# A change to a kernel

A Trainium2 kernel in Tile. Each change is traced through the code before it is run; then its result is given, and at the end why.

## The inputs

From the reference program:

~~~python
D_MODEL = 1024
BATCH = 1
SEQ = 1024
DEPTH = 2
CTX_LEN = 256
GRID_W = 64
CHUNK = 64
EPS = 1e-6
MLSTM_HEAD_DIM = 128
MLSTM_WIDTH = D_MODEL // 2
MLSTM_HEADS = MLSTM_WIDTH // MLSTM_HEAD_DIM
S5_WIDTH = D_MODEL - MLSTM_WIDTH
S5_GROUP = 16
S5_GROUPS = S5_WIDTH // S5_GROUP
S5_STATE = 64
GDN_HEAD_DIM = 128
GDN_WIDTH = D_MODEL
GDN_HEADS = GDN_WIDTH // GDN_HEAD_DIM
FFN_HIDDEN = ((8 * D_MODEL + 3 * 256 - 1) // (3 * 256)) * 256
EVEN_IN = 4 * MLSTM_WIDTH + 4 * MLSTM_HEADS + S5_WIDTH
ODD_IN = 4 * GDN_WIDTH + 4 * GDN_HEADS
kernel_name = "hybrid_mlstm_s5_gdn_prefix_dit"
~~~

The reference program's inputs, by name, type and shape:

~~~text
x: float32 [1, 1024, 1024]
c: float32 [1, 1024]
ctx: float32 [1, 256, 1024]
c_ctx: float32 [1024]
ada_w: float32 [2, 1024, 6144]
ada_b: float32 [2, 6144]
norm1_w: float32 [2, 1024]
norm2_w: float32 [2, 1024]
ffn_w1: float32 [2, 1024, 2816]
ffn_w3: float32 [2, 1024, 2816]
ffn_w2: float32 [2, 2816, 1024]
final_norm_w: float32 [1024]
ev_w_in: float32 [1, 1024, 2576]
ev_i_bias: float32 [1, 2, 4]
ev_f_bias: float32 [1, 2, 4]
ev_head_norm_w: float32 [1, 512]
ev_lam_re: float32 [1, 2, 32, 64]
ev_lam_im: float32 [1, 2, 32, 64]
ev_log_dt: float32 [1, 2, 32]
ev_b_re: float32 [1, 2, 32, 64, 16]
ev_b_im: float32 [1, 2, 32, 64, 16]
ev_c_re: float32 [1, 2, 32, 16, 64]
ev_c_im: float32 [1, 2, 32, 16, 64]
ev_d: float32 [1, 512]
ev_w_glu: float32 [1, 512, 1024]
ev_w_out: float32 [1, 1024, 1024]
od_w_in: float32 [1, 1024, 4128]
od_conv_w: float32 [1, 3, 3, 1, 3072]
od_a_log: float32 [1, 2, 8]
od_dt_bias: float32 [1, 2, 8]
od_head_norm_w: float32 [1, 1024]
od_w_out: float32 [1, 1024, 1024]
~~~

## The kernel

This version passes the check below. Parts that the changes do not touch are left out, as marked.

~~~python
from contextlib import ExitStack
import concourse.bass as bass
import concourse.tile as tile
from concourse import mybir
F32 = mybir.dt.float32
F32R = mybir.dt.float32r
BF16 = mybir.dt.bfloat16
I32 = mybir.dt.int32
AF = mybir.ActivationFunctionType
ALU = mybir.AluOpType
AX = mybir.AxisListType
PSUM = bass.MemoryType.PSUM
DRAM = bass.MemoryType.DRAM
P = 128
D = 1024
KB = D // P
NCTX = 256
NLAT = 1024
T = NCTX + NLAT
NCH = T // P
CHUNKS = [(0, 256), (256, 512), (768, 512)]
EPS = 1e-6
BIG = -1.0e30
# ... lines 24 to 30 stand in the diff
    def __init__(self, tc, ins, out, dumps=None, stop=None):
        self.tc = tc
        self.nc = tc.nc
        self.ins = ins
        self.out = out
        self.dumps = dumps or {}
        self.stop = stop
    def dump(self, name, ap):
        if name in self.dumps:
            self.nc.sync.dma_start(out=self.dumps[name], in_=ap)
    def pool(self, name, bufs=1, space=None, st=None, other=False):
        if other:
            self.tc.swap_default_side()
            try:
                return self.pool(name, bufs, space, st)
            finally:
                self.tc.swap_default_side()
        kw = {} if space is None else {"space": space}
        if space is not DRAM:
            kw["reuse_waits"] = "tile"
        return (st or self.ctx).enter_context(self.tc.tile_pool(name=name, bufs=bufs, **kw))
# ... lines 52 to 60 left out
        self.ones = c.tile([P, P], F32, name="ones")
        nc.vector.memset(self.ones, 1.0)
    def rsqrt(self, out, v, pool, shape, iters=3):
        nc = self.nc
        t = pool.tile(shape, I32, name="rs_i")
        nc.vector.tensor_scalar(out=t, in0=v.bitcast(I32), scalar1=1, scalar2=None,
                                op0=ALU.logical_shift_right)
        nc.vector.tensor_scalar(out=out.bitcast(I32), in0=t, scalar1=-1.0, scalar2=float(0x5F3759DF),
                                op0=ALU.mult, op1=ALU.add)
        a = pool.tile(shape, F32, name="rs_a")
        for _ in range(iters):
# ... lines 72 to 90 stand in the diff
        mm = self.nc.tensor.matmul
        mm(ps, lh, rh, start=first, stop=False)
        mm(ps, lh, rl, start=False, stop=False)
        mm(ps, ll, rh, start=False, stop=last)
    def dense(self, w, rhs, kb, n, c0=0, order=None, mid=0):
        ps = self.psd.tile([P, 512], F32, name="pd")
        for j, k in enumerate(order or range(kb)):
            if mid and j == kb // 2:
                self.pull(mid)
            self.mm3(ps[:, :n], (w[0][:, k, c0:c0 + P], w[1][:, k, c0:c0 + P]), rhs(k), j == 0, j == kb - 1)
        return ps[:, :n]
    def cond_prepare(self):
        nc, ins = self.nc, self.ins
        with self.tc.tile_pool(name="cp", bufs=1) as cp:
# ... lines 105 to 108 left out
            nc.scalar.activation(out=th, in_=rows, func=AF.Tanh, scale=0.5)
            nc.vector.scalar_tensor_tensor(out=th, in0=th, scalar=1.0, in1=rows, op0=ALU.add, op1=ALU.mult)
            ps = self.psm.tile([P, 512], F32, name="c_ps", tag="pm")
# ... lines 112 to 117 left out
            for i in range(2):
                br = cp.tile([48, P], F32, name=f"b_rows{i}")
                nc.sync.dma_start(out=br, in_=ins["ada_b"][i].rearrange("(k p) -> k p", p=P))
                pb = self.psm.tile([P, 512], F32, name="b_ps", tag="pm")
# ... lines 122 to 129 left out
            pn = self.psm.tile([P, 512], F32, name="n_ps", tag="pm")
# ... lines 131 to 133 left out
            self.hnw = self.const.tile([P, 4], F32, name="hnw")
            nc.vector.tensor_scalar(out=self.hnw, in0=self.ncols[:, 32:36], scalar1=0.5, scalar2=None, op0=ALU.mult)
# ... lines 136 to 140 left out
    def cond_steps(self, i, m):
        nc = self.nc
        w = self.ins["ada_w"][i]
        ps = self.psm.tile([P, 512], F32, name="a_ps", tag="pm")
        for k in range(KB):
            raw = self.araw.tile([P, D], F32, name="a_raw")
            nc.sync.dma_start(out=raw, in_=w[k * P:(k + 1) * P, m * D:(m + 1) * D])
            for j in range(4):
                nc.tensor.matmul(ps[32 * j:32 * j + 32, :256], self.svec[:, k], raw[:, j * 256:(j + 1) * 256],
# ... lines 150 to 154 left out
        pt = self.psm.tile([P, 512], F32, name="a_pt", tag="pm")
# ... lines 156 to 170 left out
    def norm_rstd(self, ssum_cols, n, scale=1.0 / D):
        nc = self.nc
        v = self.small.tile([P, 16], F32, name="nv")
        nc.vector.tensor_scalar(out=v[:, :n], in0=ssum_cols, scalar1=scale, scalar2=EPS, op0=ALU.mult, op1=ALU.add)
# ... lines 175 to 182 left out
    def norm_feed(self, key, b, x, first=0, last=KB - 1):
        nc = self.nc
        n = x.shape[-1]
        if b == first:
# ... lines 187 to 197 left out
    def norm_sums(self, key, n):
        ps = self.psm.tile([P, 512], F32, name="ns_ps", tag="pm")
        for j in range(n // P):
            for k, t in enumerate(self.sums[key]):
                self.nc.tensor.matmul(ps[:, j:j + 1], t[:, j * P:(j + 1) * P], self.ones[:, 0:1], start=(k == 0), stop=(k == 1))
        return ps[:, :n // P]
    def acts(self, ci):
        n = CHUNKS[ci][1]
        return tuple(self.hy.tile([P, KB, n], F32R, name=f"h{p}{ci}") for p in "hl")
    def norm_part(self, i, s, ci, o, n, hs, rstd=None):
        nc = self.nc
        if rstd is None:
# ... lines 210 to 212 left out
        rb = self.psm.tile([P, 512], F32, name="nb_ps", tag="pm")[:, :n]
# ... lines 214 to 217 left out
        def low(b, tmp):
            nc.vector.scalar_tensor_tensor(out=hl[:, b], in0=tmp, scalar=self.mod[:, i, 24 * s + b, v:v + 1],
                                           in1=hh[:, b].bitcast(F32), op0=ALU.add, op1=ALU.subtract)
        last = None
        for b in range(KB):
# ... lines 223 to 226 left out
            if last is not None:
# ... lines 228 to 232 left out
    def pull(self, n=1):
        for _ in range(n):
            if next(self.side, self_end) is self_end:
# ... lines 236 to 240 left out
    def in_order(self):
        e = mybir.EngineType
        return self.tc.manual_schedule(engines={e.PE, e.Activation, e.DVE, e.Pool})
    def run(self):
        with ExitStack() as ctx:
# ... lines 246 to 248 left out
            self.psd = self.pool("psd", 4, PSUM)
            self.psm = self.pool("psm", 4, PSUM)
            self.wraw = self.pool("wraw", 2)
            self.wsp = self.pool("wsp", 2)
            self.w_lo_engine = self.nc.gpsimd
# ... lines 254 to 256 left out
    def load_x(self):
# ... lines 258 to 260 left out
        for ci, (t0, n) in enumerate(CHUNKS):
            xt = self.xp.tile([P, KB, n], F32, name=f"x{ci}")
            self.x.append(xt)
            src = self.ins["ctx"][0] if ci == 0 else self.ins["x"][0]
            r0 = 0 if ci == 0 else t0 - NCTX
            for j in range(n // P):
                raw = self.araw.tile([P, D], F32, name="a_raw")
                nc.sync.dma_start(out=raw, in_=src[r0 + j * P:r0 + (j + 1) * P, :])
                sq = self.araw.tile([P, D], BF16, name="xsq", bufs=1)
                ti = t0 // P + j
                nc.scalar.activation(out=sq, in_=raw, func=AF.Square, accum_out=self.ssq[:, ti:ti + 1])
# ... lines 272 to 326 left out
    def mlstm_gate_rows(self, hs, gp):
        nc, ins = self.nc, self.ins
        w_in = ins["ev_w_in"][0]
        raw = gp.tile([P, KB, 16], F32, name="wg_raw")
        nc.sync.dma_start(out=raw, in_=w_in[:, 2048:2064].rearrange("(k p) n -> p k n", p=P))
        hi, lo = (self.wsp.tile([P, KB * P], F32R, name=f"w_{x}").rearrange("p (k n) -> p k n", n=P) for x in ("hi", "lo"))
# ... lines 333 to 345 left out
        for ci, (t0, n) in enumerate(CHUNKS):
# ... lines 347 to 349 left out
    def mlstm_gates(self, gk):
# ... lines 351 to 353 left out
        gp = self.pool("mgt", 1, st=tmp)
        gt = gp.tile([P, NCH, 4, 4], F32, name="gtok")
        for c0 in range(0, NCH, 4):
# ... lines 357 to 397 left out
        for c0 in range(0, NCH, 4):
# ... lines 399 to 430 left out
        for c0 in range(0, NCH, 8):
# ... lines 432 to 438 left out
        psm = self.psm.tile([P, 512], F32, name="g_psm", tag="pm")
# ... lines 440 to 477 left out
        for c0, k in ((0, 4), (6, 4), (4, 2)):
# ... lines 479 to 504 left out
        h, c0, k = g
# ... lines 506 to 510 left out
        nc.scalar.copy(out=sst[:, :k * P], in_=pst[:, :k * P])
# ... lines 512 to 529 left out
        h, c0, k = g
# ... lines 531 to 567 left out
        h, c0, k = g
# ... lines 569 to 603 left out
    def take(gen, n):
        for _ in range(n):
            if next(gen, self_end) is self_end:
                return
            yield
    def run_pieces(self, *streams):
        with self.tc.manual_schedule(engines={mybir.EngineType.PE}):
            for _ in self.merge(streams):
                pass
# ... lines 613 to 622 left out
    def s5_poles(self, keep):
        nc, ins = self.nc, self.ins
# ... lines 625 to 630 left out
        with ExitStack() as s1:
# ... lines 632 to 651 left out
            kf, rr, po = new("kf"), new("rr"), new("po")
# ... lines 653 to 760 left out
        self.s5 = (pr, pi, npi, bb, ct)
    def s5_in_matrices(self, st):
# ... lines 763 to 765 left out
        for r in range(2):
            for a0 in range(0, 16, 4):
# ... lines 768 to 780 left out
                for a in range(0, 4, 2):
                    wt = p.tile([P, 2, 2, P], F32, name="s5_wt", bufs=2)
                    pb = self.psm.tile([P, 512], F32, name="s5_pb", tag="pm")
                    for i in range(4):
                        nc.tensor.transpose(pb[:, i * P:(i + 1) * P], w[i % 2][:, a + i // 2].rearrange("p q s -> p (q s)"), self.ident)
                    nc.scalar.copy(out=wt.rearrange("p a i n -> p (a i n)"), in_=pb)
                    nc.sync.dma_start(out=self.wb_dr[a0 + a:a0 + a + 2, :, r].rearrange("a p i n -> p a i n"), in_=wt)
                    yield
    def s5_out_matrices(self):
        nc = self.nc
        V = nc.vector
        pr, pi, npi, bb, ct = self.s5
        with ExitStack() as s1:
# ... lines 794 to 802 left out
            for q in range(4):
                kt = p.tile([P, 240], F32, name="s5_kt", bufs=2)
                for r in range(2):
# ... lines 806 to 813 left out
                    for ri, (b0, b1) in enumerate(((pr, npi), (npi, pr))):
# ... lines 815 to 817 left out
                        ett(o, x1, o, ALU.add if ri == 0 else ALU.subtract)
# ... lines 819 to 822 left out
                    pk = self.psm.tile([P, 512], F32, name="s5_pk", tag="pm")
# ... lines 824 to 830 left out
                    else:
                        V.tensor_copy(kt[:, 0:112], pk[:, 0:112])
                        mid = kt[:, 112:128]
                        V.tensor_tensor(out=mid, in0=mid, in1=pk[:, 112:128], op=ALU.add)
                        V.scalar_tensor_tensor(out=mid, in0=eye, scalar=self.ncols[:, 36 + q:37 + q], in1=mid, op0=ALU.mult, op1=ALU.add)
                        nc.sync.dma_start(out=tv[:, q], in_=bass.AP(kt.tensor, kt.offset, [kt.ap[0], [16, 8], [1, P]]))
                    yield
    def s5_inputs(self, hs, mp):
# ... lines 839 to 841 left out
        for ub in range(4):
            w = self.load_w(w_in, 0, KB, 2064 + ub * P)
            for ci, (t0, n) in enumerate(CHUNKS):
                ps = self.dense(w, lambda k: (hs[ci][0][:, k], hs[ci][1][:, k]), KB, n)
                ut = mp.tile([P, 512], F32, name="mp_t")[:, :n].rearrange("p (s c) -> p s c", s=8)
                nc.scalar.copy(out=ut[:, ::-1], in_=ps.rearrange("p (c s) -> p s c", s=8))
                nc.sync.dma_start(out=self.u_dr[ub * P:(ub + 1) * P, :, t0 // 8:(t0 + n) // 8], in_=ut)
# ... lines 849 to 853 left out
    def s5_states(self, sp, tp):
        nc, C = self.nc, self.C5
# ... lines 856 to 858 left out
        s5l = ExitStack()
        ld = self.pool("s5l", 2, st=s5l)
        for a in range(16):
# ... lines 862 to 864 left out
            wb = ld.tile([P, 2, 2, P], F32, name="s5_wb")
            nc.sync.dma_start(out=wb, in_=self.wb_dr[a])
            for r in range(2):
                ps = self.psm.tile([P, 512], F32, name="s5_ps", tag="pm")
                for ri in range(2):
                    for j in range(2):
                        nc.tensor.matmul(ps[64 * j:64 * j + 64, ri * C:(ri + 1) * C], wb[:, r, ri, 64 * j:64 * j + 64], u[:, j],
                                         start=True, stop=True)
                src = ps[:, :2 * C].rearrange("p (i c) -> p i c", i=2)
                if r == 0:
                    nc.scalar.copy(out=bst[:, :, a, 0, 1:1 + C], in_=src)
                else:
                    nc.scalar.copy(out=bst[:, :, a, 1, 0:32], in_=src[:, :, 0:32])
                    nc.scalar.copy(out=bst[:, :, a, 1, 33:33 + C - 32], in_=src[:, :, 32:C])
                yield
        s5l.close()
# ... lines 881 to 884 left out
        for i in range(1, C):
# ... lines 886 to 898 left out
    def s5_outputs(self, st):
        nc, C, bst = self.nc, self.C5, self.bst
        self.y_dr = self.dr.tile([8, 32, 16, C], F32, name="y5_dr")
        zl = self.pool("s5y", 2, st=st, other=True)
        for a in range(16):
# ... lines 904 to 911 left out
            ps = self.psd.tile([P, 512], F32, name="s5_py", tag="pd")
            for j in range(2):
                o = ps[:, j * C:(j + 1) * C]
# ... lines 915 to 917 left out
                mm(o, w[:, 0], bst[:, j, a, 0, 0:C], start=False, stop=False)
                mm(o[:, 0:32], w[:, 1], bst[:, j, a, 1, 1:33], start=False, stop=False)
                mm(o[:, 32:C], w[:, 1], bst[:, j, a, 1, 34:162], start=False, stop=True)
            n = 2 * C
            y = ps[:, :n]
            g1 = zl.tile([P, 2 * C], F32, name="s5_g1")
# ... lines 924 to 926 left out
            nc.scalar.activation(out=g1, in_=g1, func=AF.Tanh, scale=0.7978845608028654)
            nc.vector.scalar_tensor_tensor(out=g1, in0=g1, scalar=1.0, in1=y, op0=ALU.add, op1=ALU.mult)
            for j in range(2):
                nc.sync.dma_start(out=self.y_dr[:, 2 * a + j], in_=g1[:, j * C:(j + 1) * C])
            yield
    def entry(self):
# ... lines 933 to 935 left out
        hs = []
        nc = self.nc
        for ci, (t0, n) in enumerate(CHUNKS):
            rstd = self.norm_rstd(self.ssq[:, t0 // P:(t0 + n) // P], n // P)
            hs.append(self.acts(ci))
            for _ in self.norm_part(0, 0, ci, 0, n, hs[ci], rstd):
                pass
            nc.sync.dma_start(out=self.x_dr[:, :, t0:t0 + n].rearrange("k p t -> p k t"), in_=self.x[ci])
        return hs
    def mlstm_project(self, hs, mp):
        nc = self.nc
        w_in = self.ins["ev_w_in"][0]
        self.p_dr = self.dr.tile([16, P, T], F32, name="p_dr")
        for h in range(4):
            for i, (f, sc) in ((1, (AF.Copy, 128.0 ** -0.5)), (2, (AF.Copy, 1.0)), (0, (AF.Copy, 1.0)), (3, (AF.Tanh, 0.5))):
                w = self.load_w(w_in, 0, KB, i * 512 + h * P)
                for ci, (t0, n) in enumerate(CHUNKS):
                    ps = self.dense(w, lambda k: (hs[ci][0][:, k], hs[ci][1][:, k]), KB, n)
                    t = mp.tile([P, 512], F32, name="mp_t")[:, :n]
                    nc.scalar.activation(out=t, in_=ps, func=f, scale=sc)
                    nc.sync.dma_start(out=self.p_dr[4 * h + i, :, t0:t0 + n], in_=t)
                    yield
# ... lines 958 to 965 stand in the diff
            raw = gq.tile([P, 4, C], F32, name="glu_raw")
            nc.sync.dma_start(out=raw, in_=self.y_dr[t].rearrange("(k g) q c -> (g q) k c", k=4))
            o = slice(t * C, (t + 1) * C)
            nc.scalar.activation(out=yh[:, :, o], in_=raw, func=AF.Copy, scale=0.5)
# ... lines 970 to 1023 stand in the diff
        for ci in chunks:
            for d in range(half, KB):
                block(d, ws[d - half], ci, 1 if d == half else 2)
                self.pull(1 if d == half else 2)
            self.set_side(after(ci))
    def ffn_load(self, i, m):
        return [self.load_w(self.ins[w][i], 0, KB, m * P) for w in ("ffn_w1", "ffn_w3")]
    def ffn(self, i, chunks, hs, w0, st, cond, unit, after):
        nc, ins = self.nc, self.ins
        w2 = ins["ffn_w2"][i]
        G = 2 if i == 0 else 3
        nt = sum(CHUNKS[ci][1] for ci in chunks)
        gp = self.pool("fg", G + 1, st=st)
# ... lines 1037 to 1040 left out
        def up(m, w, mid=0):
            gh = gp.tile([P, nt], F32R, name="g_hi")
            gl = gp.tile([P, nt], F32R, name="g_lo")
            for ci in chunks:
                t0, n = CHUNKS[ci][0] - T + nt, CHUNKS[ci][1]
                rhs = lambda k: (hs[ci][0][:, k], hs[ci][1][:, k])
                p1 = self.dense(w[0], rhs, KB, n, mid=mid)
                self.pull(mid)
                p3 = self.dense(w[1], rhs, KB, n, mid=4 * mid)
                self.pull(5 * mid)
                th = self.ntmp.tile([P, 512], F32, name="ntmp")
                nc.scalar.activation(out=th[:, :n], in_=p1, func=AF.Tanh, scale=0.5)
                nc.vector.scalar_tensor_tensor(out=th[:, :n], in0=th[:, :n], scalar=1.0, in1=p1, op0=ALU.add, op1=ALU.mult)
                nc.vector.tensor_tensor(out=th[:, :n], in0=th[:, :n], in1=p3, op=ALU.mult)
                nc.scalar.activation(out=gh[:, t0:t0 + n], in_=th[:, :n], func=AF.Copy, scale=0.5)
                nc.vector.scalar_tensor_tensor(out=gl[:, t0:t0 + n], in0=th[:, :n], scalar=0.5, in1=gh[:, t0:t0 + n].bitcast(F32),
                                               op0=ALU.mult, op1=ALU.subtract)
            gates[m] = (gh, gl)
        def down_block(ms, w, d, c0, ci, o, n):
            t0 = CHUNKS[ci][0] - T + nt + o
            rhs = lambda k: (gates[ms[k]][0][:, t0:t0 + n], gates[ms[k]][1][:, t0:t0 + n])
            ps = self.dense(w, rhs, len(ms), n, c0)
# ... lines 1063 to 1065 left out
        def down(ms, last):
            load = lambda d0: self.load_w(w2, ms[0] * P, len(ms), d0 * P, n=nw * P, pool=wp if last and d0 >= 2 * nw else None)
            if not last:
                for d0 in range(0, KB, nw):
                    w = load(d0)
                    for d in range(nw):
                        for ci in chunks:
                            down_block(ms, w, d0 + d, d * P, ci, 0, CHUNKS[ci][1])
                return
            ws = [load(d0) for d0 in range(0, KB, nw)]
            self.order.enter_context(self.in_order())
            for ci in chunks:
                n = min(unit, CHUNKS[ci][1])
                for o in range(0, CHUNKS[ci][1], n):
                    for d in range(KB):
                        down_block(ms, ws[d // nw], d, d % nw * P, ci, o, n)
                        self.norm_feed((ci, o), d, self.x[ci][:, d, o:o + n])
                        self.pull((0, 1, 0, 1, 2, 2, 2, 2)[d])
                    self.set_side(after(ci, o, n))
        groups = [list(range(max(m, 0), m + G)) for m in range(nb % G - G if nb % G else 0, nb, G)]
        up(0, w0, 1)
        self.set_side(iter(()))
        self.order.close()
        def more(m):
            up(m, self.ffn_load(i, m))
            for _ in range(4):
                next(cond, None)
        for gi, ms in enumerate(groups):
            for m in ms[1:]:
                more(m)
            if gi + 1 < len(groups):
                more(groups[gi + 1][0])
            down(ms, gi + 1 == len(groups))
    def layer0(self):
        self.x_dr = self.dr.tile([KB, P, T], F32, name="x_dr")
        self.ydr = self.dr.tile([KB, P, T], F32, name="ydr")
# ... lines 1102 to 1108 stand in the diff
            self.s5k = self.pool("s5q", 1, st=sk)
            with ExitStack() as s1:
                self.xp = self.pool("xp", 1, st=s1)
                self.araw = self.pool("araw", 3, st=s1)
                self.ntmp = self.pool("ntmp", 2, st=s1)
                self.cond_prepare()
                self.s5_poles(mg)
                hs = self.entry()
            s5p = self.pool("s5s", 1, st=s5, other=True), self.pool("s5t", 2, st=s5, other=True)
            mp = self.pool("mp", 2, st=s0, other=True)
            gr = self.pool("mgr", 1, st=s0, other=True)
# ... lines 1120 to 1122 left out
            with ExitStack() as s1:
                self.run_pieces((self.s5_inputs(hs, mp), 12), (self.s5_in_matrices(s1), 16))
            self.run_pieces((rows, 3))
            self.run_pieces((self.take(proj, NP), NP), (self.s5_states(*s5p), 16))
            self.run_pieces((self.take(proj, 3), 3))
            self.run_pieces((self.take(proj, NQ), NQ), (self.s5_out_matrices(), 8))
            sk.close()
            self.run_pieces((self.take(proj, NR), NR), (self.mlstm_gates(mg), 9))
            self.araw = self.pool("araw", 4, st=s0)
            self.run_pieces((proj, 45 - NP - NQ - NR), (self.cond_many([(0, m) for m in range(2, 5)]), 24))
        with ExitStack() as s0:
            wp = self.pool("mh", 1, st=s0)
            dp = self.pool("mh2", 2, st=s0)
            sp = self.pool("mhs", 2, st=s0)
            heads = self.mlstm_outputs(dp, wp, sp)
            s5out = self.s5_outputs(s5)
# ... lines 1139 to 1157 stand in the diff
            return self.norm_part(i, 1, ci, 0, CHUNKS[ci][1], hs[ci])
# ... lines 1159 to 1165 stand in the diff
            self.ffn(i, chunks, hs, w0, s0, self.cond_many(cond), 512 if i == 0 else 256, lambda ci, o, n: after(ci, o, n, hn))
        return hn
    def layer1_norm(self, ci, o, n, hs):
        if o == 0:
            hs[ci] = self.acts(ci)
        yield from self.norm_part(1, 0, ci, o, n, hs[ci])
        if ci > 0:
            t0 = CHUNKS[ci][0] + o
            self.nc.sync.dma_start(out=self.x_dr[:, :, t0:t0 + n].rearrange("k p t -> p k t"), in_=self.x[ci][:, :, o:o + n])
    LCH = 8
    def odd_consts(self, c):
# ... lines 1177 to 1180 left out
        with ExitStack() as s1:
            t = self.pool("oct", 1, st=s1, other=True)
# ... lines 1183 to 1229 left out
    def gdn_gates(self, hs, gk):
        nc, ins = self.nc, self.ins
        tmp = ExitStack()
        gp = self.pool("dgt", 1, st=tmp, other=True)
        w_in = ins["od_w_in"][0]
        raw = gp.tile([P, KB, 32], F32, name="dg_raw")
        nc.sync.dma_start(out=raw, in_=w_in[:, 4096:4128].rearrange("(k p) n -> p k n", p=P))
        hi = gp.tile([P, KB, P], F32R, name="dg_hi")
        lo = gp.tile([P, KB, P], F32R, name="dg_lo")
        for w in (hi, lo):
            nc.vector.memset(w.bitcast(F32), 0.0)
        raw4 = raw.rearrange("p k (g h) -> p k g h", h=8)
        hi4 = hi.rearrange("p k (g x) -> p k g x", x=32)[:, :, :, 0:8]
        lo4 = lo.rearrange("p k (g x) -> p k g x", x=32)[:, :, :, 0:8]
        nc.vector.tensor_copy(hi4, raw4)
        nc.vector.tensor_tensor(out=lo4, in0=raw4, in1=hi4.bitcast(F32), op=ALU.subtract)
        bias = gp.tile([P, 1], F32, name="dg_bias")
# ... lines 1247 to 1249 left out
        grow = gp.tile([P, T], F32, name="dg_row")
        for ci, (t0, n) in enumerate(CHUNKS):
            ps = self.dense((hi, lo), lambda k: (hs[ci][0][:, k], hs[ci][1][:, k]), KB, n)
            nc.scalar.activation(out=grow[:, t0:t0 + n], in_=ps, func=AF.Identity, bias=bias)
        S = [P, 2, NCH, 8]
        gt = gp.tile([P, 4, NCH, 8], F32, name="dg_t")
        for c0 in range(0, NCH, 4):
            k = min(4, NCH - c0)
            pt = self.psm.tile([P, 512], F32, name="dg_pt", tag="pm")
# ... lines 1259 to 1262 left out
        ab = gp.tile([P, 4, NCH, 8], F32, name="dg_ab")
        nc.scalar.activation(out=ab, in_=gt, func=AF.Abs)
        nc.scalar.activation(out=ab, in_=ab, func=AF.Exp, scale=-1.0)
        nc.scalar.activation(out=ab, in_=ab, func=AF.Ln, bias=1.0)
        al = gp.tile([P, 2, 8], F32, name="dg_al")
# ... lines 1268 to 1270 left out
        g = gp.tile(S, F32, name="dg_g")
# ... lines 1272 to 1274 left out
        nc.vector.scalar_tensor_tensor(out=self.lnb.rearrange("p r c h -> p (r c h)"), in0=gt[:, 2:4].rearrange("p r c h -> p (r c h)"), scalar=0.0,
                                       in1=ab[:, 2:4].rearrange("p r c h -> p (r c h)"), op0=ALU.min, op1=ALU.subtract)
# ... lines 1277 to 1279 left out
        ps = self.psm.tile([P, 512], F32, name="dg_ps", tag="pm")
# ... lines 1281 to 1291 left out
        tmp.close()
    def conv_prepare(self, st):
# ... lines 1294 to 1296 left out
        with ExitStack() as s1:
# ... lines 1298 to 1300 left out
            pt = self.psm.tile([P, 512], F32, name="cv_pt", tag="pm")
# ... lines 1302 to 1312 left out
    def conv_input(self, hs, w, img, chunks, mid=0):
        nc = self.nc
        g, l = img
        for ci in chunks:
            t0, n = CHUNKS[ci]
            ps = self.dense(w, lambda k: (hs[ci][0][:, k], hs[ci][1][:, k]), KB, n, mid=mid)
            if ci == 0:
                nc.scalar.copy(out=l[:, 1:1 + NCTX], in_=ps)
            else:
                r0 = 1 + (t0 - NCTX) // 64
                nc.scalar.copy(out=g[:, r0:r0 + n // 64, 1:65], in_=ps.rearrange("p (r c) -> p r c", c=64))
            self.pull(mid)
    def conv_block(self, hs, w0, blk, out, with_ctx, pool):
# ... lines 1326 to 1328 left out
        if blk not in self.early:
            w = self.load_w(self.ins["od_w_in"][0], 0, KB, w0)
            self.conv_input(hs, w, img, (0, 1, 2) if with_ctx else (1, 2), mid=1)
# ... lines 1332 to 1335 left out
        nc.scalar.activation(out=al, in_=g[:, 1:17, 1:65], func=AF.Copy, scale=wc(4))
# ... lines 1337 to 1340 left out
        if with_ctx:
            ac = acc[:, 0:NCTX]
            nc.scalar.activation(out=ac, in_=l[:, 1:1 + NCTX], func=AF.Copy, scale=wc(4))
            for i in (3, 5):
                nc.vector.scalar_tensor_tensor(out=ac, in0=l[:, i - 3:i - 3 + NCTX], scalar=wc(i), in1=ac, op0=ALU.mult, op1=ALU.add)
        for t0 in range(0, off + NLAT, 512):
            n = min(512, off + NLAT - t0)
# ... lines 1348 to 1353 left out
        for c0 in range(0, nch, 4):
# ... lines 1355 to 1366 left out
    def gdn_gate(self, hs, h, qp):
        nc = self.nc
        w = self.load_w(self.ins["od_w_in"][0], 0, KB, 3 * D + h * P)
        for ci in (1, 2):
            t0, n = CHUNKS[ci]
# ... lines 1372 to 1433 left out
        for c0 in (2, 6):
# ... lines 1435 to 1445 left out
        for c0, k in ((0, 2), (2, 4), (6, 4)):
# ... lines 1447 to 1536 left out
    def gdn_inverse(self, h, t, dp, sp):
# ... lines 1538 to 1541 left out
        for c0, k in ((0, 2), (6, 4), (2, 4)):
# ... lines 1543 to 1545 left out
            for lv in range(2):
                if lv == 1:
# ... lines 1548 to 1555 left out
                    nc.scalar.copy(out=flat(r1), in_=pt[:, :k * P])
                    yield
                pw = self.psd.tile([P, 512], F32, name="e_pw", tag="pd")
# ... lines 1559 to 1561 left out
                nc.scalar.copy(out=flat(w1), in_=pw[:, :k * P])
                pp = self.psd.tile([P, 512], F32, name="e_pp", tag="pd")
# ... lines 1564 to 1571 left out
    def gdn_recur(self, h, t, pool, dp, sp):
# ... lines 1573 to 1578 left out
        acc = [self.psd.tile([P, 512], F32, name="e_acc", tag="pd") for _ in range(2)]
# ... lines 1580 to 1583 left out
        banks = lambda nm: [self.psm.tile([P, 512], F32, name=nm, tag="pm")[:, :P] for r in range(2)]
        for i in range(NCH):
# ... lines 1586 to 1589 left out
            else:
                pk, rr = banks("e_pk"), tiles("e_rr")
                for r, c in enumerate(cc):
                    nc.tensor.matmul(pk[r], kT[:, sl[r]], S[r], start=True, stop=True)
                for r, c in enumerate(cc):
                    nc.vector.scalar_tensor_tensor(out=rr[r], in0=pk[r], scalar=nE[:, r, c:c + 1], in1=vt[:, c], op0=ALU.mult, op1=ALU.add)
            pu, u, ud = banks("e_pu"), tiles("e_u"), tiles("e_ud")
            for r, c in enumerate(cc):
                nc.tensor.matmul(pu[r], Y[r][:, c], rr[r], start=True, stop=True)
            for r, c in enumerate(cc):
                if i < NCH - 1:
                    nc.scalar.activation(out=ud[r], in_=pu[r], func=AF.Copy, scale=self.gD[:, h, r, c:c + 1])
            for r, c in enumerate(cc):
                if c >= 2:
                    nc.scalar.copy(out=u[r], in_=pu[r])
            Sn = [None, None]
            if i < NCH - 1:
                ps, Sn = banks("e_ps"), tiles("e_S")
                for r, c in enumerate(cc):
                    nc.tensor.matmul(ps[r], kt[:, c], ud[r], start=True, stop=True)
                for r, c in enumerate(cc):
# ... lines 1611 to 1614 left out
            for r, c in enumerate(cc):
# ... lines 1616 to 1623 left out
        for a in (1, 0):
            nc.scalar.copy(out=o[:, 4 * a:4 * a + 4].rearrange("p c d -> p (c d)"), in_=acc[a])
# ... lines 1626 to 1628 left out
    def gdn_finish(self, h, t, sp):
# ... lines 1630 to 1632 left out
        for c0 in (4, 0):
# ... lines 1634 to 1643 left out
            pt = self.psd.tile([P, 512], F32, name="e_py", tag="pd")
# ... lines 1645 to 1649 left out
        nc.sync.dma_start(out=self.ydr[h, :, NCTX:], in_=z)
    def gdn_heads(self, pool, dp, sp):
        def drive(main, fill):
            while True:
                with self.tc.high_priority(offset=600):
                    if next(main, self_end) is self_end:
# ... lines 1656 to 1677 left out
    def layer1(self):
# ... lines 1679 to 1688 left out
        hs = self.hs
        s1 = ExitStack()
        self.conv_prepare(s1)
        self.early = (8, 0)
        w = [self.load_w(self.ins["od_w_in"][0], 0, KB, c0) for c0 in (D, 0)]
# ... lines 1694 to 1698 left out
        self.order.close()
        self.xst.close()
        with ExitStack() as s0:
            oc = self.pool("oc", 1, st=s0, other=True)
            gk = self.pool("dg", 1, st=s0, other=True)
            with s1:
# ... lines 1705 to 1712 left out
                order = ExitStack()
                for h in range(8):
                    if h == 0:
                        self.gdn_gates(hs, gk)
                        self.odd_consts(oc)
                        bp = self.pool("db", 1, st=s0, other=True)
                        self.base_prepare(bp)
                        order.enter_context(self.tc.manual_schedule(engines={mybir.EngineType.PE}))
# ... lines 1721 to 1723 left out
                self.set_side(iter(()))
                self.gdn_base(6, 2, bp)
                order.close()
            self.hst.close()
            with ExitStack() as s1:
                pool = self.pool("e1", 1, st=s1)
                dp = self.pool("e2", 2, st=s1)
                sp = self.pool("e3", 2, st=s1)
                self.c0 = pool.tile([P, NCH, 3, P], F32, name="e_c0")
                self.oz = pool.tile([P, 2, NCH, P], F32, name="e_oz")
# ... lines 1734 to 1748 stand in the diff
        rstd = self.norm_rstd(self.norm_sums((ci, o), n), n // P)
        for j in range(n // P):
            ot = self.fin.tile([P, D], F32, name="fin_o")
            for hf in range(2):
                pt = self.psm.tile([P, 512], F32, name="fin_ps", tag="pm")
                for b in range(4):
                    nc.tensor.transpose(pt[:, b * P:(b + 1) * P], xs[hf * 4 + b][:, j * P:(j + 1) * P], self.ident)
                nc.vector.scalar_tensor_tensor(out=ot[:, hf * 512:hf * 512 + 512], in0=pt, scalar=rstd[:, j:j + 1],
                                               in1=self.finw[:, hf * 512:hf * 512 + 512], op0=ALU.mult, op1=ALU.mult)
                yield
            r0 = CHUNKS[ci][0] + o - NCTX + j * P
            nc.sync.dma_start(out=self.out[0, r0:r0 + P, :], in_=ot)
# ... lines 1761 to 1764 left out
_INS = ["x", "c", "ctx", "c_ctx", "ada_w", "ada_b", "norm1_w", "norm2_w", "ffn_w1", "ffn_w3", "ffn_w2", "final_norm_w",
        "ev_w_in", "ev_i_bias", "ev_f_bias", "ev_head_norm_w", "ev_lam_re", "ev_lam_im", "ev_log_dt", "ev_b_re", "ev_b_im",
        "ev_c_re", "ev_c_im", "ev_d", "ev_w_glu", "ev_w_out", "od_w_in", "od_conv_w", "od_a_log", "od_dt_bias",
        "od_head_norm_w", "od_w_out"]
# ... lines 1769 to 1773 left out
    arrays, ins = {}, {}
# ... lines 1775 to 1777 left out
        ins[name] = nc.dram_tensor(f"in_{name}_dram", a.shape, mybir.dt.from_np(a.dtype), kind="ExternalInput").ap()
# ... lines 1779 to 1783 left out
~~~

## The check

Each version is built for the chip and then run in the instruction-level simulator with its race detector on. The run must end, and the outputs must be finite and agree with the reference within bounds. A version can fail by a data race, a semaphore race, a deadlock, NaN or inf, wrong values, a read of memory that it has not written, or a refusal by the build. The simulator fills memory that was never written with NaN and refuses most reads of bytes that still belong to an earlier tile. Tile gives a tile its slot at its first write; tiles of one tag take their slots in the order in which the code first writes them, while other ready work may be reordered; a deadlock over slots is found when the kernel is built.

## Change 1, to the kernel above

~~~diff
--- before.py
+++ after.py
@@ -24,7 +24,7 @@
 FFN = 2816
 HP = 400
 Y1, Y2, Y3, Y4, Y5 = 3, 4, 3, 1, 2
-N1, N2, N3, M1 = 25, 20, 95, 5
+N1, N2, N3, M1, M2 = 25, 20, 95, 5, 7
 NP, NQ, NR = 4, 10, 8
 self_end = object()
 class Kernel:
@@ -72,19 +72,18 @@
             nc.vector.tensor_tensor(out=a, in0=out, in1=out, op=ALU.mult)
             nc.vector.scalar_tensor_tensor(out=a, in0=a, scalar=-0.5, in1=v, op0=ALU.mult, op1=ALU.mult)
             nc.vector.scalar_tensor_tensor(out=out, in0=a, scalar=1.5, in1=out, op0=ALU.add, op1=ALU.mult)
-    def load_w(self, w, r0, kb, c0, n=P, scale=None, pool=None):
-        nc = self.nc
-        raw = self.wraw.tile([P, KB * P], F32, name="w_raw")[:, :kb * n].rearrange("p (k n) -> p k n", n=n)
-        nc.sync.dma_start(out=raw, in_=w[r0:r0 + kb * P, c0:c0 + n].rearrange("(k p) n -> p k n", p=P))
+    def load_w(self, w, r0, kb, cols, n=P, pool=None):
+        nc = self.nc
+        cols = cols if isinstance(cols, tuple) else (cols,)
+        m = n * len(cols)
+        raw = self.wraw.tile([P, KB * P], F32, name="w_raw")[:, :kb * m].rearrange("p (k n) -> p k n", n=m)
+        for j, c in enumerate(cols):
+            nc.sync.dma_start(out=raw[:, :, j * n:(j + 1) * n], in_=w[r0:r0 + kb * P, c:c + n].rearrange("(k p) n -> p k n", p=P))
         pool = pool or self.wsp
-        hi = pool.tile([P, KB * P], F32R, name="w_hi")[:, :kb * n].rearrange("p (k n) -> p k n", n=n)
-        lo = pool.tile([P, KB * P], F32R, name="w_lo")[:, :kb * n].rearrange("p (k n) -> p k n", n=n)
-        if scale is None:
-            nc.scalar.copy(out=hi, in_=raw)
-            self.w_lo_engine.tensor_tensor(out=lo, in0=raw, in1=hi.bitcast(F32), op=ALU.subtract)
-        else:
-            nc.scalar.activation(out=hi, in_=raw, func=AF.Copy, scale=scale)
-            nc.vector.scalar_tensor_tensor(out=lo, in0=raw, scalar=scale, in1=hi.bitcast(F32), op0=ALU.mult, op1=ALU.subtract)
+        hi = pool.tile([P, KB * P], F32R, name="w_hi")[:, :kb * m].rearrange("p (k n) -> p k n", n=m)
+        lo = pool.tile([P, KB * P], F32R, name="w_lo")[:, :kb * m].rearrange("p (k n) -> p k n", n=m)
+        nc.scalar.copy(out=hi, in_=raw)
+        self.w_lo_engine.tensor_tensor(out=lo, in0=raw, in1=hi.bitcast(F32), op=ALU.subtract)
         return hi, lo
     def mm3(self, ps, lhs, rhs, first, last):
         (lh, ll), (rh, rl) = lhs, rhs
@@ -958,8 +957,8 @@
     def s5_glu(self, st):
         nc, C = self.nc, self.C5
         wg = self.ins["ev_w_glu"][0]
-        gp = self.pool("glu", 1, st=st)
-        gq = self.pool("gluq", 2, st=st)
+        gp = self.pool("glu", 1, st=st, other=True)
+        gq = self.pool("gluq", 2, st=st, other=True)
         yh = gp.tile([P, 4, 8 * C], F32R, name="glu_h")
         yl = gp.tile([P, 4, 8 * C], F32R, name="glu_l")
         for t in range(8):
@@ -970,54 +969,69 @@
             nc.vector.scalar_tensor_tensor(out=yl[:, :, o], in0=raw, scalar=0.5, in1=yh[:, :, o].bitcast(F32), op0=ALU.mult, op1=ALU.subtract)
             yield
         for m in range(4):
-            wa = self.load_w(wg, 0, 4, m * P, scale=0.5)
-            wb = self.load_w(wg, 0, 4, 512 + m * P)
+            w = self.load_w(wg, 0, 4, (m * P, 512 + m * P))
             bo = gq.tile([P, C, 8], F32, name="glu_o")
             for s0, ns in ((0, 3), (3, 3), (6, 2)):
                 sl = slice(s0 * C, (s0 + ns) * C)
                 rhs = lambda k: (yh[:, k, sl], yl[:, k, sl])
-                pg = self.dense(wb, rhs, 4, ns * C)
+                pg = self.dense(w, rhs, 4, ns * C, P)
                 th = gq.tile([P, 3 * C], F32, name="glu_t")
                 nc.scalar.activation(out=th[:, :ns * C], in_=pg, func=AF.Tanh, scale=0.5)
-                pa = self.dense(wa, rhs, 4, ns * C)
+                pa = self.dense(w, rhs, 4, ns * C)
                 nc.vector.scalar_tensor_tensor(out=bo[:, :, s0:s0 + ns].rearrange("p c s -> p s c"), in0=th[:, :ns * C].rearrange("p (s c) -> p s c", c=C),
                                                scalar=1.0, in1=pa.rearrange("p (s c) -> p s c", c=C), op0=ALU.add, op1=ALU.mult)
+                if s0 == 6:
+                    nc.sync.dma_start(out=self.ydr[4 + m], in_=bo.rearrange("p c s -> p (c s)"))
                 yield
-            nc.sync.dma_start(out=self.ydr[4 + m], in_=bo.rearrange("p c s -> p (c s)"))
-    def out_proj(self, i, w_out, chunks, st, scale, first, after):
+    def open_y(self, chunks):
+        self.hst, self.yst = ExitStack(), ExitStack()
+        self.hy = self.pool("hy", 1, st=self.hst)
+        self.oq = self.pool("oq", 2, st=self.yst)
+        self.ys = {ci: self.acts(ci) for ci in chunks}
+    def load_y(self, k, scale):
+        nc = self.nc
+        for ci, (yh, yl) in self.ys.items():
+            t0, n = CHUNKS[ci]
+            raw = self.oq.tile([P, 512], F32, name="y_raw")
+            nc.sync.dma_start(out=raw[:, :n], in_=self.ydr[k, :, t0:t0 + n])
+            nc.scalar.activation(out=yh[:, k], in_=raw[:, :n], func=AF.Copy, scale=scale)
+            nc.vector.scalar_tensor_tensor(out=yl[:, k], in0=raw[:, :n], scalar=scale, in1=yh[:, k].bitcast(F32), op0=ALU.mult, op1=ALU.subtract)
+    def out_proj(self, i, w_out, chunks, st, first, after):
         nc = self.nc
         wr = self.pool("wr", KB // 2, st=st)
-        oq = self.pool("oq", 2, st=st)
-        ys = {}
+        ys = self.ys
         for ci in chunks:
-            t0, n = CHUNKS[ci]
-            yh, yl = ys[ci] = self.acts(ci)
-            for k in self.late:
-                raw = oq.tile([P, 512], F32, name="y_raw")
-                nc.sync.dma_start(out=raw[:, :n], in_=self.ydr[k, :, t0:t0 + n])
-                f = scale(k)
-                if f is None:
-                    nc.scalar.copy(out=yh[:, k], in_=raw[:, :n])
-                    nc.vector.tensor_tensor(out=yl[:, k], in0=raw[:, :n], in1=yh[:, k].bitcast(F32), op=ALU.subtract)
-                else:
-                    nc.scalar.activation(out=yh[:, k], in_=raw[:, :n], func=AF.Copy, scale=f)
-                    nc.vector.scalar_tensor_tensor(out=yl[:, k], in0=raw[:, :n], scalar=f, in1=yh[:, k].bitcast(F32), op0=ALU.mult, op1=ALU.subtract)
-        for ci in chunks:
-            t0, n = CHUNKS[ci]
-            x = self.x[ci] = self.xp.tile([P, KB, n], F32, name=f"x{ci}")
-            nc.sync.dma_start(out=x, in_=self.x_dr[:, :, t0:t0 + n].rearrange("k p t -> p k t"))
-        def block(d, w, ci, mid=0):
-            n = CHUNKS[ci][1]
-            ps = self.dense(w, lambda k: (ys[ci][0][:, k], ys[ci][1][:, k]), KB, n, order=self.late, mid=mid)
+            self.x[ci] = self.xp.tile([P, KB, CHUNKS[ci][1]], F32, name=f"x{ci}")
+        for d in range(0, KB, 2):
+            for ci in chunks:
+                t0, n = CHUNKS[ci]
+                nc.sync.dma_start(out=self.x[ci][:, d:d + 2], in_=self.x_dr[d:d + 2, :, t0:t0 + n].rearrange("k p t -> p k t"))
+        def update(d, ci, ps):
             g = self.mod[:, i, 16 + d, (1 if ci == 0 else 0):(2 if ci == 0 else 1)]
             xd = self.x[ci][:, d]
             nc.vector.scalar_tensor_tensor(out=xd, in0=ps, scalar=g, in1=xd, op0=ALU.mult, op1=ALU.add)
             self.norm_feed((ci, 0), d, xd)
+        def block(d, w, ci, mid=0):
+            update(d, ci, self.dense(w, lambda k: (ys[ci][0][:, k], ys[ci][1][:, k]), KB, CHUNKS[ci][1], mid=mid))
         half = KB // 2
-        for d in range(half):
-            w = self.load_w(w_out, 0, KB, d * P)
-            for ci in chunks:
-                block(d, w, ci)
+        with self.tc.manual_schedule(engines={mybir.EngineType.PE}):
+            ws = [self.load_w(w_out, 0, KB, d * P) for d in range(2)]
+            ps = {}
+            for ks in (range(KB - 1), (KB - 1,)):
+                for d, w in enumerate(ws):
+                    for ci in chunks:
+                        n = CHUNKS[ci][1]
+                        if (d, ci) not in ps:
+                            pool, tag = (self.psd, "pd") if len(ps) < 4 else (self.psm, "pm")
+                            ps[d, ci] = pool.tile([P, 512], F32, name="po", tag=tag)[:, :n]
+                        for k in ks:
+                            self.mm3(ps[d, ci], (w[0][:, k], w[1][:, k]), (ys[ci][0][:, k], ys[ci][1][:, k]), k == 0, k == KB - 1)
+                        if k == KB - 1:
+                            update(d, ci, ps[d, ci])
+            for d in range(2, half):
+                w = self.load_w(w_out, 0, KB, d * P)
+                for ci in chunks:
+                    block(d, w, ci)
         ws = [self.load_w(w_out, 0, KB, d * P, pool=wr) for d in range(half, KB)]
         first()
         self.order.enter_context(self.in_order())
@@ -1102,7 +1116,7 @@
         so = ExitStack()
         self.even_consts()
         mg = self.pool("mg", 1, st=so)
-        s5 = ExitStack()
+        s5, sg = ExitStack(), ExitStack()
         with ExitStack() as s0:
             sk = ExitStack()
             self.hy = self.pool("hp", 1, st=s0)
@@ -1139,19 +1153,24 @@
             self.run_pieces((self.take(heads, N1), N1), (self.take(s5out, M1), M1))
             self.run_pieces((self.take(heads, N2), N2), (s5out, 16 - M1))
             s5.close()
-            self.run_pieces((heads, N3), (self.s5_glu(s0), 13))
+            glu = self.s5_glu(sg)
+            self.run_pieces((heads, N3), (self.take(glu, M2), M2))
         so.close()
-        self.hst = ExitStack()
-        self.hs = self.out_ffn(0, self.ins["ev_w_out"][0], (0, 1, 2), lambda k: self.hnw[:, k:k + 1] if k < 4 else None,
-                               (0, 1, 2, 3, 4, 5, 6, 7), [(0, 5)] + [(1, m) for m in range(6)], self.layer1_norm)
-    def out_ffn(self, i, w_out, chunks, scale, late, cond, after):
-        self.hy = self.pool("hy", 1, st=self.hst)
+        self.open_y((0, 1, 2))
+        for h in range(4):
+            self.load_y(h, self.hnw[:, h:h + 1])
+        for m in range(4):
+            if 3 * m + 4 > M2:
+                self.run_pieces((self.take(glu, 3), 3))
+            self.load_y(4 + m, 0.5)
+        sg.close()
+        self.hs = self.out_ffn(0, self.ins["ev_w_out"][0], (0, 1, 2), [(0, 5)] + [(1, m) for m in range(6)], self.layer1_norm)
+    def out_ffn(self, i, w_out, chunks, cond, after):
         xst = self.xst = ExitStack()
         self.xp = self.pool("xp", 1, st=xst, other=True)
         self.nacc = self.pool("nacc", 3, st=xst, other=True)
         self.ntmp = self.pool("ntmp", 4, st=xst, other=True)
         self.sums = {}
-        self.late = late
         hs, hn = {}, {}
         def norm2(ci):
             hs[ci] = self.acts(ci)
@@ -1159,7 +1178,8 @@
         w0 = []
         self.order = ExitStack()
         with ExitStack() as s0:
-            self.out_proj(i, w_out, chunks, s0, scale, lambda: w0.extend(self.ffn_load(i, 0)), norm2)
+            self.out_proj(i, w_out, chunks, s0, lambda: w0.extend(self.ffn_load(i, 0)), norm2)
+        self.yst.close()
         with ExitStack() as s0:
             if cond:
                 self.araw = self.pool("araw", 2, st=s0, other=True)
@@ -1734,15 +1754,19 @@
                 nc.gpsimd.memset(self.c0, 0.0)
                 nc.gpsimd.memset(self.oz, 0.0)
                 self.gdn_heads(pool, dp, sp)
-        self.hst = ExitStack()
-        self.fin = self.pool("fin", 2, st=self.hst)
+        fst = ExitStack()
+        self.fin = self.pool("fin", 2, st=fst)
         self.finw = self.fin.tile([P, D], F32, name="fin_w", bufs=1)
         nc.sync.dma_start(out=self.finw, in_=self.ins["final_norm_w"].rearrange("(o n) -> o n", o=1).to_broadcast([P, D]))
-        self.out_ffn(1, self.ins["od_w_out"][0], (1, 2), lambda k: 0.5, tuple(range(KB)), [], self.final)
+        self.open_y((1, 2))
+        for k in range(KB):
+            self.load_y(k, 0.5)
+        self.out_ffn(1, self.ins["od_w_out"][0], (1, 2), [], self.final)
         self.set_side(iter(()))
         self.order.close()
         self.xst.close()
         self.hst.close()
+        fst.close()
     def final(self, ci, o, n, _):
         nc = self.nc
         xs = [self.x[ci][:, b, o:o + n] for b in range(KB)]
~~~

### Trace

1. The diff in order.
 - Constants: `M2 = 7` is new.
 - `load_w`: `scale` goes; a tuple of columns may fill `w_raw`, `w_hi` and `w_lo`, with one DMA per column group.
 - `s5_glu`: pools `glu` and `gluq` move to the other side; one tuple load replaces `wa` and `wb`; the DMA to `ydr[4 + m]` moves before the last yield of each m.
 - `open_y` and `load_y`: new; pools `hy` and `oq`, tiles `h{p}{ci}` and `y_raw`, reads of `ydr[k]`.
 - `out_proj`: the y loads leave it; x arrives in pairs of rows of KB; the first two d blocks hold PSUM groups open in `pd` and `pm`.
 - `layer0`: new stack `sg`; `s5_glu` is run in parts, interleaved with `load_y`.
 - `out_ffn`: drops `scale` and `late`; closes `yst`.
 - `layer1`: `fst` holds `fin`; `open_y((1, 2))` and eight `load_y` calls.

2. `load_w` with a tuple. For `(m * P, 512 + m * P)`, n = 128 and m = 256, so kb * m = 4 * 256 = 1024 = KB * P, which exactly fills the row of `w_raw`. The DMA for j = 0 fills columns 0 to 127 of each k and that for j = 1 fills 128 to 255, so `nc.scalar.copy(out=hi, in_=raw)` reads only written bytes. In the glu, c0 = P takes the second half and c0 = 0 the first, at most column 256. In the FFN, `n=nw * P` with an integer column gives m = n, the old shape. The low part runs on `w_lo_engine` with all operands in SBUF, which GpSimd can reach.

3. Arithmetic of the glu. Is the removed factor lost? The old `wa` was scaled by 0.5, so `bo` was half of (tanh + 1) * pa. Now `bo` is twice that, and `self.load_y(4 + m, 0.5)` halves it in both high and low parts. Heads 0 to 3 keep `self.hnw[:, h:h + 1]`, and layer 1 keeps 0.5 for every k. The values agree, provided the data are there.

4. The open PSUM groups. In layer 0 the six pairs (d, ci) take four `pd` tiles and then two `pm` tiles, one bank each. On the second pass k = 7 adds with start false, and no other group's first matmul enters those banks because each live tile has its own bank. The Trainium skill's PSUM page says a first matmul clears bits only over its own 2 KiB bank and the quadrants written, so the partial sums stay. In layer 1 the four pairs all sit in `pd`. Later blocks take `pd` again after `update` has read the earlier tiles. Two weight tiles fit `wsp` with 2 buffers.

5. x in pairs. d = 0, 2, 4 and 6 cover rows 0 to 7 of each `self.x[ci]` before `update` uses them. That closes.

6. Who writes `ydr[4 + m]` before `load_y(4 + m, 0.5)`? The write stands under `if s0 == 6:`, before the third yield of trip m. The number of yields ahead of it decides everything. The first loop is `for t in range(8):`, and its body ends with `yield` at the same indentation as the `yl` instruction, so it yields eight times, t = 0 to 7. Then each m yields three times. The m = 0 write precedes yield 11, m = 1 yield 14, m = 2 yield 17, m = 3 yield 20.

7. A disagreement to resolve. The passing code gave `s5_glu` the weight 13, while the printed loops give 20 yields. If a weight cut the stream off, the old code would have lost the last `ydr` blocks and failed, so the weight there only sets a pace. `take` is different: `for _ in range(n): if next(gen, self_end) is self_end: return` is a hard limit of n calls. `self.take(glu, M2)` therefore makes at most seven steps.

8. The new sequence by hand. After `take(glu, 7)` the generator stands at its seventh yield, t = 6; no glu matmul has been issued and none of `ydr[4]` to `ydr[7]` is written. Heads write their own rows of `ydr`. Then:
 - m = 0: `3 * m + 4 > M2` is 4 > 7, false; no step; `load_y(4, 0.5)` reads `ydr[4]`.
 - m = 1: 7 > 7, false; `load_y(5, 0.5)` reads `ydr[5]`.
 - m = 2: 10 > 7, true; three steps bring yields 8 to 10, that is t = 7 and two pieces of m = 0; `load_y(6, 0.5)` reads `ydr[6]`.
 - m = 3: 13 > 7, true; yields 11 to 13; `ydr[4]` is written only now, and `ydr[7]` is read unwritten.
 The test `3 * m + 4` fits a prologue of one yield, not of eight.

9. Could anything reorder the write before the read? Dependencies follow the order in which the code issues the accesses, so a read issued first gets no edge from a later write; the later write of `ydr[4]` would wait for the read instead. For rows 5 to 7 no write is ever issued: after 13 steps the generator stops, and `sg.close()` follows. No other printed line writes those rows in layer 0; `self.ydr = self.dr.tile([KB, P, T], ...)` is a fresh DRAM tile there, and `gdn_finish` writes only in layer 1. Every schedule thus has `load_y` fetching bytes nobody wrote, which then enter `y_raw`, `hy` and all the projections.

10. Remaining places, briefly. `yst` closes after `wr`, leaving `hy` below it open for the FFN, and reuse of the `h{p}{ci}` slots follows the last matmuls on y as before. In layer 1 `fst` opens before `hst` and closes after it, a consistent stack order. For the space that `glu` takes on the other side, a total cannot be formed from the printed lines.

11. Weighing. The space question is only possible; the count in steps 6 to 9 is certain on every schedule and comes early, at the first glu `load_y` in layer 0. Never-written DRAM would carry NaN onward, but the first fault met should be the read itself of `ydr[4]`, with NaN in the output as the second way it could be reported. The forecast is a read of memory that was never written.

Verdict before the run: it reads memory that it has not written, or goes out of bounds (chance of passing: 5 in 100).

### Result

The version produced NaN or inf.

~~~text
NonfiniteError: ydr_83 has 32768 nan elements, 100%
~~~

## Trying a fix

Steps 6 to 8 found it: eight prologue yields, not one. The message's 32768 elements are 128 * 256, chunk 0 of `ydr[4]`, read by `load_y(4, 0.5)`. `M2` and the test are to count eight; changing both keeps the interleaving by m.

~~~diff
--- before.py
+++ after.py
@@ -25,5 +25,5 @@
 HP = 400
 Y1, Y2, Y3, Y4, Y5 = 3, 4, 3, 1, 2
-N1, N2, N3, M1, M2 = 25, 20, 95, 5, 7
+N1, N2, N3, M1, M2 = 25, 20, 95, 5, 14
 NP, NQ, NR = 4, 10, 8
 self_end = object()
@@ -1161,5 +1161,5 @@
             self.load_y(h, self.hnw[:, h:h + 1])
         for m in range(4):
-            if 3 * m + 4 > M2:
+            if 3 * m + 11 > M2:
                 self.run_pieces((self.take(glu, 3), 3))
             self.load_y(4 + m, 0.5)
~~~

Fourteen steps issue the writes of `ydr[4]` and `ydr[5]`. The tests 11 > 14 and 14 > 14 are false, 17 and 20 are true, so yields 17 and 20 precede the reads of `ydr[6]` and `ydr[7]`. The remaining risk is a later fault in the split PSUM groups, which the NaN stopped from showing. A pass is likely. Chance of passing: 86 in 100.

The patched version passed the check.

The run confirms the count: with `M2` at 14 and the test at 11, the check passes (not run on a chip). The patch cures the fault. Fourteen glu pieces, not seven, now share the `run_pieces` call with the heads; no part of the change is given up. That the NaN lay in `ydr[4]` is inferred from the code: the message names no row.

## Why change 1 failed

The rule is that a read gets an edge only from writes issued before it, and never-written memory is NaN in the simulator. The check's statement gives the second half, the order in which the code issues the accesses the first. Before the change, `(self.s5_glu(s0), 13)` went whole into `run_pieces`, ahead of every load of `ydr` by `out_proj`. By the code a chip would be harmed too (not run): stale DRAM bytes enter the output projection.

The trace in hindsight. The forecast was right about the failure and its cause, but the report came as NaN, not as the kind that the verdict named. Steps 6 and 8 decided it, and they hold. Step 11 put NaN second, "with NaN in the output as the second way it could be reported"; the message reports NaN in the bytes of `ydr` itself, so the read and the NaN are one event. Step 7 leaned on the body of `merge`, which is left out, and step 8's "Heads write their own rows" on lines also left out. The patched version changes only these counts and passes, which agrees with steps 2 to 5.

To carry over. When a generator is cut into counted pieces with `take`, number its yields including every prologue loop, and check that the pieces taken before a read include the write of what it reads.
